# A change to a kernel

A Trainium2 kernel in raw Bass. Each change is traced through the code before it is run; then its result is given, and at the end why.

## The inputs

From the reference program:

~~~python
D_MODEL = 1024
BATCH = 1
SEQ = 256
DEPTH = 1
GDN_HEADS = 8
GDN_DK = 128
GDN_DV = 128
GDN_CONV = 4
GDN_CHUNK = 64
MLA_HEADS = 8
MLA_Q_RANK = 384
MLA_KV_RANK = 256
MLA_NOPE = 128
MLA_ROPE = 64
MLA_V = 128
ROPE_THETA = 10000.0
Q_BLOCK = 128
D_FF = 2816
FFN_CONV = 3
EPS = 1e-6
SPLIT_SIZES = (
    3 * GDN_HEADS * GDN_DK if GDN_DK == GDN_DV else 2 * GDN_HEADS * GDN_DK + GDN_HEADS * GDN_DV,
    GDN_HEADS * GDN_DV,
    GDN_HEADS,
    GDN_HEADS,
    MLA_Q_RANK,
    MLA_KV_RANK,
    MLA_ROPE,
    D_MODEL,
    D_MODEL,
)
D_IN = sum(SPLIT_SIZES)
SSD_EXPAND = 2
SSD_D_INNER = SSD_EXPAND * D_MODEL
SSD_HEAD_DIM = 64
SSD_N_HEADS = SSD_D_INNER // SSD_HEAD_DIM
SSD_N_GROUPS = 4
SSD_D_STATE = 128
SSD_CONV = 4
SSD_CHUNK = 128
SSD_CONV_DIM = SSD_D_INNER + 2 * SSD_N_GROUPS * SSD_D_STATE
ATT_HEAD_DIM = 64
ATT_N_HEADS = D_MODEL // ATT_HEAD_DIM
ATT_N_KV = 4
ATT_WINDOW = 128
ATT_BLOCK = 128
ATT_SCALE = ATT_HEAD_DIM ** -0.5
ROPE_THETA_2 = 500000.0
def setup_inputs(seed=0):
    out = dict(first_inputs(seed))
    for name, value in second_inputs(seed + 1).items():
        if name != "x":
            out[name + "_2"] = value
    return out
def setup_inputs(seed=0):
    import zlib
    import numpy as np
    out = dict(_drawn_inputs(seed))
    spreads = {}
    factors = {'mla_q_norm_g': 5.277,
     'mla_kv_norm_g': 2.962,
     'conv_b_2': 3.19,
     'ssd_norm_g_2': 3.843,
     'q_norm_g_2': 7.802,
     'k_norm_g_2': 8.0,
     'sinks_2': 52.976,
     'norm2_g_2': 2.867,
     'b_router_group_2': 7.979,
     'b_router_expert_2': 5.308}
    for name, (base, spread) in spreads.items():
        noise = np.random.default_rng([zlib.crc32(name.encode()), seed]).standard_normal(out[name].shape)
        drawn = base * np.exp(spread * noise) if base else spread * noise
        out[name] = __import__('jax').numpy.asarray(drawn.astype(out[name].dtype))
    for name, factor in factors.items():
        out[name] = (out[name] * factor).astype(out[name].dtype)
    return out
~~~

## The kernel

This version passes the check below. Parts that the changes do not touch are left out, as marked.

~~~python
from contextlib import ExitStack
import numpy as np
import concourse.bass as bass
from concourse import mybir
F32 = mybir.dt.float32
I32 = mybir.dt.int32
U32 = mybir.dt.uint32
ALU = mybir.AluOpType
ACT = mybir.ActivationFunctionType
AX = mybir.AxisListType
P = 128
SEQ = 256
TT = SEQ // P
D = 1024
KD = D // P
# ... lines 16 to 19 left out
LEVELS = 7
# ... lines 21 to 23 left out
D_FF = 2816
KF = D_FF // P
# ... lines 26 to 39 left out
assert GROUPS >= 2 * SEQ // CAP
RING = 6
SLOT = 2048
COLS = dict(norm_mix=8, conv_qkv=96, gdn_norm=1, mla_q=3, mla_kv=2, norm_ffn=8, conv_ffn=132,
# ... lines 44 to 51 stand in the diff
        out[name] = (at, n)
        at += n
    return out, at
# ... lines 55 to 60 stand in the diff
         + [("w_qkv", i, 2048) for i in (8, 9, 10, 11)] + [("w_o_mla", i, 2048) for i in range(4)]
         + [("w_gates", i, 2048) for i in range(8)] + [("w_o_gdn", i, 2048) for i in range(4)]
         + [("w_out", i, 2048) for i in range(4)]
         + [("w_up", i, 2048) for i in range(22)] + [("w_down", i, 1408) for i in range(16)]
         + [("w_xbc2", i, 2048) for i in range(12)] + [("w_z2", i, 2048) for i in range(8)]
         + [("w_att2", i, 2048) for i in range(6)] + [("w_gates2", i, 2048) for i in range(8)]
         + [("w_ssd_out2", i, 2048) for i in range(8)] + [("w_attn_out2", i, 2048) for i in range(4)]
         + [("w_out2", i, 2048) for i in range(4)])
# ... lines 69 to 74 left out
def build(nc, A, out):
    ctx = ExitStack()
    with ctx:
        sems = {}
        def S(name):
            if name not in sems:
                sems[name] = ctx.enter_context(nc.semaphore(name))
            return sems[name]
# ... lines 83 to 86 left out
        col_sb, row_sb, con_sb = sb("col_sb", [P, NCOL]), sb("row_sb", [P, NROW]), sb("con_sb", [P, NCON])
        w_ab, w_dt, w_rt = sb("w_ab", [P, KD, 16]), sb("w_dt", [P, KD, 32]), sb("w_rt", [P, KD, 72])
        pos_sb = sb("pos_sb", [P, TT], I32)
        xT, hT = sb("xT", [P, KD, SEQ]), sb("hT", [P, KD, SEQ])
        def col(name, i=0, n=1):
            at = COL_AT[name][0] + i
            return col_sb[:, at:at + n]
# ... lines 94 to 99 left out
        ident, upto, before, ones = con("ident"), con("upto"), con("before"), con("ones")
        levels = con("level").rearrange("p (s i) -> p s i", s=LEVELS)
        eps = con("eps")
# ... lines 103 to 113 left out
        sq = sb("sq", [P, 2048])
        qkvT = area(0, 24, SEQ)
        ffT = area(0, KF, SEQ)
        mergedT = area(2048, KD, SEQ)
# ... lines 118 to 149 left out
        merged2T = area(6144, KD, SEQ)
# ... lines 151 to 167 left out
        cv, rs, tmp = (scratch[:, 1024 * n:1024 * n + 1024].rearrange("p (a b) -> p a b", a=2) for n in range(3))
# ... lines 169 to 198 left out
        def bank_free(*key):
            return free_sem[number(*key) % 8]
        def used(*key):
            return number(*key) // 8 + 1
        def counter():
            seen = {}
            def nth(name, more=1):
                seen[name] = seen.get(name, 0) + more
                return seen[name]
# ... lines 208 to 212 left out
        over_slots = [hT[:, :, :].rearrange("p k t -> p (k t)"), sq[:, :], scratch[:, 0:SLOT]]
# ... lines 214 to 226 left out
        def _(pe):
# ... lines 228 to 235 left out
                unit_product.append(None)
                pe.wait_ge(landed[u % RING], 16 * (u // RING + 1))
                return ring[u % RING]
# ... lines 239 to 258 stand in the diff
                unit_read()
            def to_tokens(key, name, src):
                w = take_unit(name).rearrange("p (k n) -> p k n", k=KD)
                b = new(key)
                pe.wait_ge(bank_free(key), used(key) - 1)
                for t in range(TT):
                    for k in range(KD):
                        m = mm(b[:, t * 256:(t + 1) * 256], src[:, k, t * P:(t + 1) * P], w[:, k, :],
# ... lines 267 to 282 stand in the diff
                total = kt * units_per_tile
                for j in range(tiles):
                    for h in range(units_per_tile):
# ... lines 286 to 291 stand in the diff
                for u in range(first, len(unit_product)):
                    unit_product[u] = len(product) - 1
            def half_unit(key, name, src, j):
# ... lines 295 to 297 left out
                w = ring[(len(unit_product) - 1) % RING].rearrange("p (k n) -> p k n", k=KD)
                b = new(key[0], i, j)
                pe.wait_ge(bank_free(key[0], i, j), used(key[0], i, j) - 1)
                for k in range(KD):
# ... lines 302 to 313 stand in the diff
            pe.wait_ge(bank_free("latn"), used("latn") - 1)
            for k in range(KQ):
                mm(b[:, 0:SEQ], ones, sq[:, k * SEQ:(k + 1) * SEQ], start=(k == 0), stop=(k == KQ - 1))
            for k in range(KKV):
                m = mm(b[:, SEQ:2 * SEQ], ones, sq[:, (KQ + k) * SEQ:(KQ + k + 1) * SEQ],
# ... lines 319 to 322 left out
            mm(b[:, 0:SEQ], con("swap"), latT[:, 5, :], start=True, stop=True).then_inc(product_ready, 1)
# ... lines 324 to 326 left out
            mm(b[:, 0:PROB], upto, glog, start=True, stop=True).then_inc(product_ready, 1)
            for i in (5, 6, 7):
                to_features(("qkv", i), "w_qkv", hT)
# ... lines 330 to 351 left out
            for g in range(2):
# ... lines 353 to 355 left out
                mm(b[:, :], con("swap"), cv[:, g, :], start=True, stop=True).then_inc(product_ready, 1)
# ... lines 357 to 435 left out
            for hq in range(2):
                b = new("kt", hq)
                pe.wait_ge(bank_free("kt", hq), used("kt", hq) - 1)
# ... lines 439 to 520 left out
            for q in range(4):
                pe.wait_ge(bank_free("YT", LEVELS - 1, q), used("YT", LEVELS - 1, q))
# ... lines 523 to 531 left out
            for hq in range(2):
                pe.wait_ge(bank_free("kt", hq), used("kt", hq))
# ... lines 534 to 558 left out
            half_unit(("gates", 5), "w_gates", hT, 1)
# ... lines 560 to 572 left out
            half_unit(("gates", 6), "w_gates", hT, 0)
            half_unit(("gates", 6), "w_gates", hT, 1)
            for hp in range(4):
                pe.wait_ge(S("oa_squares"), nth("oa_squares"))
                b = new("oan", hp)
                pe.wait_ge(bank_free("oan", hp), used("oan", hp) - 1)
                mm(b[:, :], ones, sq[:, hp * 512:(hp + 1) * 512], start=True, stop=True).then_inc(product_ready, 1)
            half_unit(("gates", 7), "w_gates", hT, 0)
            half_unit(("gates", 7), "w_gates", hT, 1)
# ... lines 582 to 604 stand in the diff
            def fill2():
                key = next(fills, None)
                if key is not None:
                    to_tokens(key, "w_att2", hT)
# ... lines 609 to 611 left out
            mm(b[:, 0:64], upto, dA, start=True, stop=True).then_inc(product_ready, 1)
            for i in range(12):
                pe.wait_ge(bank_free("xbc", i), used("xbc", i))
            for c in range(TT):
                for j in range(4):
                    b = new("xt", c, j)
                    pe.wait_ge(bank_free("xt", c, j), used("xt", c, j) - 1)
                    for p in range(4):
                        m = nc.tensor.transpose(b[:, p * P:(p + 1) * P], xbcT[:, j * 4 + p, c * P:(c + 1) * P], ident)
# ... lines 621 to 623 left out
            for g in range(SSD_GROUPS):
                m = nc.tensor.transpose(b[:, g * P:(g + 1) * P], xbcT[:, 16 + g, 0:P], ident)
# ... lines 626 to 684 left out
            for j in range(4):
                b = new("qt2", j)
                pe.wait_ge(bank_free("qt2", j), used("qt2", j) - 1)
                for p in range(4):
                    tile, t = j * 2 + p // 2, p % 2
                    m = nc.tensor.transpose(b[:, p * P:(p + 1) * P], qkv_tok[:, t, tile * P:(tile + 1) * P], ident)
                m.then_inc(product_ready, 1)
            for j in range(2):
                b = new("kt2", j)
                pe.wait_ge(bank_free("kt2", j), used("kt2", j) - 1)
                for p in range(4):
                    kv, t = j * 2 + p // 2, p % 2
                    m = nc.tensor.transpose(b[:, p * P:(p + 1) * P], kdup[:, t, kv, :], ident)
# ... lines 698 to 705 left out
            def fill_gates2(h):
                if h % 3 == 1 and h < 15:
                    to_features(("gates2", 3 + h // 3), "w_gates2", hT)
# ... lines 709 to 714 left out
            for i in range(4):
                split_features(("o_ssd", i), "w_ssd_out2", ysT, 16, 1)
            for h in range(A_HEADS):
# ... lines 718 to 729 stand in the diff
                    pe.wait_ge(bank_free("h2t", t * 2 + j), used("h2t", t * 2 + j) - 1)
                    for p in range(4):
                        m = nc.tensor.transpose(b[:, p * P:(p + 1) * P], hT[:, j * 4 + p, t * P:(t + 1) * P], ident)
# ... lines 733 to 737 left out
            mm(b[:, 0:64], ones, oh[:, 0, :], start=True, stop=False)
            mm(b[:, 0:64], ones, oh[:, 1, :], start=False, stop=True)
            mm(b[:, 64:128], before, oh[:, 0, :], start=True, stop=True)
            mm(b[:, 128:192], ones, oh[:, 0, :], start=True, stop=False)
            m = mm(b[:, 128:192], before, oh[:, 1, :], start=False, stop=True)
# ... lines 743 to 746 left out
            mm(b[0:1, 0:P], rtx[:, 512:513], ident, start=True, stop=True).then_inc(product_ready, 1)
            for key, c0 in (("d_row", 384), ("g_row", 388)):
                b = new(key)
                pe.wait_ge(bank_free(key), used(key) - 1)
                for k in range(2):
                    for t in range(TT):
                        m = mm(b[:, k * SEQ + t * P:k * SEQ + (t + 1) * P],
                               rt[:, t, c0 + k:c0 + k + 1].to_broadcast([P, P]), ident, start=True, stop=True)
# ... lines 755 to 783 left out
            def turn(r, n):
# ... lines 785 to 787 left out
                nc.tensor.transpose(b[:, 0:P], hid[:, n, :], ident).then_inc(product_ready, 1)
# ... lines 789 to 846 left out
                out_of_hidden(r, 1)
            for n in range(4):
                scatter(GROUPS - 1, n)
# ... lines 850 to 865 stand in the diff
            def overflow(k, r):
                number_of = sp.value_load(be_row[0:1, r:r + 1], min_val=0, max_val=EXPERTS)
                expert_of = sp.value_load(be_row[0:1, P + r:P + r + 1], min_val=0, max_val=EXPERTS - 1)
                sp.dma_start(over_slots[k], A[KINDS[k]][bass.ds(expert_of, 1), :, :].rearrange("a p n -> (a p) n"),
                             cond=(number_of < EXPERTS)).then_inc(over_landed[k], 16)
            ring0 = 7
            for u, (name, r, e) in enumerate(EXPERT_UNITS):
                if u == 0:
                    sp.wait_ge(product_ready, made("o_swa", 0))
                elif ring0 <= u < ring0 + RING:
                    sp.wait_ge(product_ready, unit_product[U0 - RING + u - ring0] + 1)
                elif u == ring0 + RING:
                    sp.wait_ge(S("merged"), 8)
                elif u >= SLOTS:
                    if u == SLOTS:
                        sp.wait_ge(bank_free("be"), used("be"))
# ... lines 882 to 884 left out
                    sp.wait_ge(product_ready, made(READER[before_name], before_r, 1))
                    if u % OWN == (SLOTS + OWN - 1) % OWN:
                        overflow(KINDS.index(before_name), before_r + 1)
                sp.dma_start(expert_slots[u % SLOTS], A[name][e]).then_inc(expert_landed[u % SLOTS], 16)
            for u in range(len(EXPERT_UNITS), SLOTS + 3 * OWN * (GROUPS - 1), OWN):
                before_name, before_r, _ = EXPERT_UNITS[u - SLOTS]
                sp.wait_ge(product_ready, made(READER[before_name], before_r, 1))
                overflow(KINDS.index(before_name), before_r + 1)
            for n in range(4):
                sp.wait_ge(bank_free("scatter", GROUPS - 1, n), used("scatter", GROUPS - 1, n))
            sp.dma_start(out, xT[:, :, :]).then_inc(S("stored"), 16)
            sp.wait_ge(S("stored"), 16)
        @block.scalar
# ... lines 898 to 907 stand in the diff
                act.wait_ge(bank_free(key), used(key))
                A_(rs[:, 0, 0:SEQ], rs[:, 0, 0:SEQ], ACT.Exp, scale=-0.5).then_inc(S("rs_ready"), 1)
# ... lines 910 to 919 stand in the diff
            A_(sp_e, sp_t, ACT.Exp).then_inc(S("act_step"), 1)
            act.wait_ge(S("act_step"), nth("act_step"))
            A_(sp_e, sp_e, ACT.Ln, bias=ones[:, 0:1]).then_inc(S("sp_out"), 1)
            for i in range(3):
                act.wait_ge(product_ready, made("lat", i))
                A_(latT[:, 2 * i:2 * i + 2, :].rearrange("p k t -> p (k t)"), at("lat", i)[:, :],
                   ACT.Copy).then_inc(bank_free("lat", i), 1)
            for i in range(3):
                act.wait_ge(bank_free("lat", i), used("lat", i))
            A_(sq[:, 0:5 * SEQ], latT[:, 0:5, :].rearrange("p k t -> p (k t)"), ACT.Square)\
                .then_inc(S("lat_squares"), 1)
            act.wait_ge(product_ready, made("latn"))
            A_(rs[:, 0, 0:SEQ], at("latn")[:, 0:SEQ], ACT.Ln, bias=eps, scale=1.0 / Q_RANK)
            A_(rs[:, 0, SEQ:512], at("latn")[:, SEQ:512], ACT.Ln, bias=eps, scale=1.0 / KV_RANK).then_inc(bank_free("latn"), 1)
            act.wait_ge(bank_free("latn"), used("latn"))
            A_(rs[:, 0, :], rs[:, 0, :], ACT.Exp, scale=-0.5).then_inc(S("lat_root"), 1)
# ... lines 936 to 948 left out
            def silu_of(first):
                for i in range(first // 2, first // 2 + 4):
                    act.wait_ge(bank_free("qkv", i), used("qkv", i))
                part = qkvT[:, first:first + 8, :].rearrange("p k t -> p (k t)")
# ... lines 953 to 980 left out
            def attention(name, heads, out_of, sink, sc, PT, fill):
# ... lines 982 to 995 left out
                def weighed(h):
                    key = (name + "_o", h)
                    act.wait_ge(product_ready, made(key))
                    dst, src = out_of(h, at(key))
                    A_(dst, src, ACT.Copy).then_inc(bank_free(key), 1)
# ... lines 1001 to 1078 left out
            for hp in range(4):
                act.wait_ge(product_ready, made("oa", hp))
                A_(sq[:, hp * 512:(hp + 1) * 512], at(("oa", hp))[:, :], ACT.Square).then_inc(S("oa_squares"), 1)
            half_kept(6, 0)
            half_kept(6, 1)
            for hp in range(4):
# ... lines 1085 to 1087 left out
                A_(rs[:, hp % 2, :], at(("oan", hp))[:, :], ACT.Ln, bias=eps, scale=1.0 / P).then_inc(bank_free("oan", hp), 1)
                act.wait_ge(bank_free("oan", hp), used("oan", hp))
                A_(rs[:, hp % 2, :], rs[:, hp % 2, :], ACT.Exp, scale=-0.5).then_inc(S("oa_root"), 1)
            half_kept(7, 0)
            half_kept(7, 1)
            for i in range(4, 8):
                for j in range(2):
# ... lines 1095 to 1110 stand in the diff
            A_(dt_e, dt_t, ACT.Exp).then_inc(S("act_step"), 1)
            act.wait_ge(S("act_step"), nth("act_step"))
            A_(dt_e, dt_e, ACT.Ln, bias=ones[:, 0:1]).then_inc(S("dt_out"), 1)
            for i in range(12):
                act.wait_ge(S("conv"), nth("conv"))
                for j in range(2):
                    m = A_(xbcT[:, 2 * i + j, :], cv[:, i % 2, j * SEQ:(j + 1) * SEQ], ACT.Silu,
                           bias=col("conv_b", 2 * i + j))
                m.then_inc(bank_free("xbc", i), 1)
# ... lines 1120 to 1157 left out
            for n in range(8):
# ... lines 1159 to 1169 left out
                A_(sq[:, 0:512], cv[:, n % 2, :], ACT.Square, accum_out=ssq[:, n:n + 1]).then_inc(S("act_step"), 1)
                act.wait_ge(S("act_step"), nth("act_step"))
                A_(ssq[:, n:n + 1], ssq[:, n:n + 1], ACT.Ln, bias=eps, scale=1.0 / 512).then_inc(S("act_step"), 1)
# ... lines 1173 to 1176 left out
            A_(qk_sq[:, :, :], qkv_tok[:, :, 0:QK_HEADS * A_DIM], ACT.Square).then_inc(S("qk_squares"), 1)
            act.wait_ge(S("qk_sums"), nth("qk_sums"))
            A_(qk_r, qk_ss, ACT.Ln, bias=eps, scale=1.0 / A_DIM).then_inc(S("act_step"), 1)
# ... lines 1180 to 1204 left out
            for i in range(8):
                act.wait_ge(bank_free("gates2", i), used("gates2", i))
            for g in (gA, gB):
# ... lines 1208 to 1214 stand in the diff
                m = A_(rt[:, t, 72:80], rt[:, t, 0:8], ACT.Exp, bias=rt[:, t, 400:401], accum_out=rt[:, t, 401:402])
            m.then_inc(S("group_exp"), 1)
            for n in range(4):
# ... lines 1218 to 1250 left out
        def _(dve):
            nth = counter()
            v = nc.vector
            def stt(dst, a, scalar, b, op0=ALU.mult, op1=ALU.mult):
                return v.scalar_tensor_tensor(out=dst, in0=a, scalar=scalar, in1=b, op0=op0, op1=op1)
            def tt(dst, a, b, op):
                return v.tensor_tensor(dst, a, b, op)
            def mul(dst, a, b):
                return v.tensor_tensor(dst, a, b, ALU.mult)
            def add(dst, a, b):
                return v.tensor_tensor(dst, a, b, ALU.add)
            def ts(dst, a, s1, s2=None, op0=ALU.mult, op1=None):
# ... lines 1263 to 1273 stand in the diff
                    for j in range(2):
                        w = col(name, (2 * i + j) * taps + taps - 1 - s_)
                        z = at(key)[:, j * SEQ:(j + 1) * SEQ - s_]
                        o = cv[:, i % 2, j * SEQ + s_:(j + 1) * SEQ] if into is None else into[:, 2 * i + j, s_:SEQ]
                        m = ts(o, z, w) if s_ == 0 else stt(o, z, w, o, ALU.mult, ALU.add)
                    if s_ < taps - 1:
# ... lines 1280 to 1289 stand in the diff
            v3 = lambda ap: ap.rearrange("p (t n) -> p t n", t=TT)
            add(v3(z), pab[:, :, 0:8], rep(row("dt_bias"), TT, 8))
            v.tensor_copy(v3(bb), pab[:, :, 8:16]).then_inc(bank_free("ab"), 1)
# ... lines 1293 to 1297 left out
            stt(sp_t, z, 0.0, sp_e, ALU.max, ALU.add).then_inc(S("dve_step"), 1)
            dve.wait_ge(S("dve_step"), nth("dve_step"))
            stt(v3(glog), v3(sp_t), -1.0, rep(expA, TT, 8))
# ... lines 1301 to 1303 left out
            dve.wait_ge(S("late_loads"), nth("late_loads", 48))
            v.tensor_copy(pos_f, pos_sb[:, :]).then_inc(S("dve_step"), 1)
            dve.wait_ge(S("dve_step"), nth("dve_step"))
            for t in range(TT):
                m = ts(ang[:, t * 8:(t + 1) * 8], con("inv_freq"), pos_f[:, t:t + 1])
# ... lines 1309 to 1321 left out
            stt(red[:, 16:32], rnd[:, 16:32], -c1, ang, ALU.mult, ALU.add).then_inc(S("dve_step"), 1)
            dve.wait_ge(S("dve_step"), nth("dve_step"))
            stt(red, rnd, -c2, red, ALU.mult, ALU.add).then_inc(S("dve_step"), 1)
            dve.wait_ge(S("dve_step"), nth("dve_step"))
            stt(red, rnd, -c3, red, ALU.mult, ALU.add).then_inc(S("dve_step"), 1)
# ... lines 1327 to 1342 left out
            mul(tmp[:, 0, 0:SEQ], at("krot")[:, 0:SEQ], con("rope_sin")).then_inc(bank_free("krot"), 1)
# ... lines 1344 to 1350 left out
            for g in range(2):
                key = ("qrot", g)
                dve.wait_ge(product_ready, made(key))
                pair = qpeT[:, 2 * g:2 * g + 2, :]
                mul(pair, quads(cv[:, g, :], 2), rep(con("rope_cos"), 2, SEQ))
                mul(quads(tmp[:, g, :], 2), quads(at(key)[:, :], 2), rep(con("rope_sin"), 2, SEQ)).then_inc(bank_free(key), 1)
# ... lines 1357 to 1359 left out
            def attention(name, heads, scale, mask, sink, sc, fill):
                def maxima(h):
# ... lines 1362 to 1366 left out
                    stt(s_, at(key)[:, 0:384], scale, con(mask), ALU.mult, ALU.add).then_inc(bank_free(key), 1)
# ... lines 1368 to 1393 left out
            def l2_scale(first, scale):
                dve.wait_ge(S("l2_root"), nth("l2_root"))
                for i in range(4):
                    pair = qkvT[:, first + 2 * i:first + 2 * i + 2, :].rearrange("p k t -> p (k t)")
                    stt(pair, pair, scale, root2[:, i * 512:(i + 1) * 512]).then_inc(S("l2_normed"), 1)
# ... lines 1399 to 1411 left out
            for q in range(4):
                dve.wait_ge(S("decays"), nth("decays"))
                dec = quads(decay1[:, q, :])
                if q < 2:
                    v.tensor_copy(kds[:, q * 4:q * 4 + 4], dec[:, :, P - 1]).then_inc(S("dve_step"), 1)
                    dve.wait_ge(S("dve_step"), nth("dve_step"))
                    dve.wait_ge(product_ready, made("kt", q))
                    mul(kd[:, q * 4:q * 4 + 4, :], quads(at(("kt", q))[:, :]),
                                         b3(kds[:, q * 4:q * 4 + 4], 4, P)).then_inc(bank_free("kt", q), 1)
# ... lines 1421 to 1440 left out
            for q in range(4):
# ... lines 1442 to 1445 left out
                tt(TTr[:, q * 4:q * 4 + 4, :], rep(ident, 4, P), quads(BT[:, q % 2, :]), ALU.subtract).then_inc(S("dve_step"), 1)
# ... lines 1447 to 1450 left out
            def gated_mla(i):
                pair = slice(2 * i, 2 * i + 2)
# ... lines 1453 to 1455 left out
                mul(gB[:, pair, :], gB[:, pair, :], quads(at(("o_mla", i))[:, :], 2)).then_inc(bank_free("o_mla", i), 1)
            gated_mla(0)
            for s_ in range(1, LEVELS):
# ... lines 1459 to 1468 left out
                for q in range(4):
                    four = slice(q * 4, q * 4 + 4)
                    for key, dst in (("TY", T), ("YT", TTr)) if s_ < LEVELS - 1 else (("YT", TTr),):
# ... lines 1472 to 1475 left out
                        tt(dst[:, four, :], dst[:, four, :], quads(at(k)[:, :]), ALU.subtract).then_inc(bank_free(k), 1)
# ... lines 1477 to 1485 left out
            for hp in range(4):
                dve.wait_ge(S("oa_root"), nth("oa_root"))
                key, pair = ("oa", hp), oaT[:, 2 * hp:2 * hp + 2, :].rearrange("p k t -> p (k t)")
                stt(pair, at(key)[:, :], col("gdn_norm"), rs[:, hp % 2, :]).then_inc(bank_free(key), 1)
# ... lines 1490 to 1492 left out
            def gated(first, i, merged):
                pair = slice(2 * i, 2 * i + 2)
                dve.wait_ge(product_ready, made(first, i))
                mul(merged[:, pair, :], quads(at((first, i))[:, :], 2), gA[:, pair, :]).then_inc(bank_free(first, i), 1)
            def merge(second, out_, merged):
                for i in range(4):
                    pair = slice(2 * i, 2 * i + 2)
                    dve.wait_ge(product_ready, made(second, i))
                    if i >= 2:
                        dve.wait_ge(S("merged"), nth("merged"))
                    mul(quads(tmp[:, i % 2, :], 2), quads(at((second, i))[:, :], 2),
                                                gB[:, pair, :]).then_inc(bank_free(second, i), 1)
                    dve.wait_ge(bank_free(second, i), used(second, i))
                    add(merged[:, pair, :], merged[:, pair, :], quads(tmp[:, i % 2, :], 2)).then_inc(S("merged"), 1)
                dve.wait_ge(S("merged"), nth("merged", 2))
                residual(out_)
            def residual(name):
                for i in range(4):
                    pair = slice(2 * i, 2 * i + 2)
                    dve.wait_ge(product_ready, made(name, i))
                    add(xT[:, pair, :], xT[:, pair, :], quads(at((name, i))[:, :], 2)).then_inc(bank_free(name, i), 1)
            dve.wait_ge(S("gA_ready"), 1)
            for i in range(4):
                pair = slice(2 * i, 2 * i + 2)
                gated("o_gdn", i, mergedT)
                dve.wait_ge(bank_free("o_gdn", i), used("o_gdn", i))
# ... lines 1519 to 1525 stand in the diff
            for i in range(KF):
                if i >= 2:
                    dve.wait_ge(S("ff"), nth("ff"))
                conv(("up1", i), i, 3, "conv_ffn")
                if i >= 1:
# ... lines 1531 to 1538 stand in the diff
            dve.wait_ge(bank_free("dt"), used("dt"))
            ts(dt_t, dt_, -1.0).then_inc(S("dve_step"), 1)
            dve.wait_ge(S("dve_step"), nth("dve_step"))
            tt(dt_t, dt_t, dt_, ALU.min).then_inc(S("dt_in"), 1)
            dve.wait_ge(S("dt_out"), nth("dt_out"))
            stt(dt_, dt_, 0.0, dt_e, ALU.max, ALU.add).then_inc(S("dve_step"), 1)
            dve.wait_ge(S("dve_step"), nth("dve_step"))
            stt(v32(dA), v32(dt_), -1.0, rep(expA2, TT, 32)).then_inc(S("dA"), 1)
            for i in range(12):
                if i >= 2:
                    dve.wait_ge(bank_free("xbc", i - 2), used("xbc", i - 2))
                conv(("xbc", i), i, 4, "conv2")
            dve.wait_ge(bank_free("xbc", 10), used("xbc", 10))
            dve.wait_ge(bank_free("xbc", 11), used("xbc", 11))
# ... lines 1553 to 1558 left out
            def mask_rows(n):
# ... lines 1560 to 1562 left out
                add(quads(decay2[:, n % 4, :]), quads(at(("arow", n))[:, :]), rep(con("neg_late"), 4, P))\
# ... lines 1564 to 1575 left out
            def y_turned(n):
                c, g = n // 4, n % 4
                dve.wait_ge(product_ready, made("ynt", n))
                mul(ysT[:, g * 4:g * 4 + 4, c * P:(c + 1) * P], quads(at(("ynt", n))[:, :]),
                                      b3(col("ssd_norm", g * 4, 4), 4, P)).then_inc(bank_free("ynt", n), 1)
            mask_rows(0)
            mask_rows(1)
            for n in range(8):
                c, g = n // 4, n % 4
                part = slice(g * 512, (g + 1) * 512)
# ... lines 1586 to 1606 left out
                mul(by_head(y), by_head(xs_tok[:, c, part]), b3(row("d_skip")[:, g * 8:g * 8 + 8], 8, 64)).then_inc(S("dve_step"), 1)
# ... lines 1608 to 1618 left out
                mul(y, y, zs[:, c, part]).then_inc(S("yz"), 1)
# ... lines 1620 to 1662 left out
            m.then_inc(S("q_tok2"), 1)
            attention("swa", A_HEADS, ATT_SCALE, "swa_mask", True, sc2, lambda h: None)
            dve.wait_ge(S("gates2"), 2)
# ... lines 1666 to 1672 stand in the diff
            dve.wait_ge(bank_free("route"), used("route"))
            both = range(TT)
            for t in both:
# ... lines 1676 to 1689 left out
            for t in both:
                m = ts(rt[:, t, 88:96], con("iota")[:, 0:8], rt[:, t, 112:113], op0=ALU.is_equal)
# ... lines 1692 to 1762 left out
            for n in range(2, SEQ // CAP):
                stt(nblk, cnt, float(n * CAP), nblk, ALU.is_gt, ALU.add).then_inc(S("dve_step"), 1)
                dve.wait_ge(S("dve_step"), nth("dve_step"))
            v.tensor_tensor_scan(incl, ones[:, 0:64], nblk, 0.0, ALU.mult, ALU.add).then_inc(S("dve_step"), 1)
# ... lines 1767 to 1769 left out
            stt(over_add, start, float(P), con("own_base"), ALU.mult, ALU.subtract).then_inc(S("dve_step"), 1)
# ... lines 1771 to 1777 left out
            add(dest, rank, rep(con("own_base"), TT, EXPERTS)).then_inc(bank_free("counts"), 1)
# ... lines 1779 to 1784 left out
            stt(dest, block_, float(OWN * CAP), dest, ALU.mult, ALU.add).then_inc(S("dve_step"), 1)
# ... lines 1786 to 1797 left out
            ts(rtx[:, 384:448], incl, con("part")[:, 0:1], op0=ALU.is_le).then_inc(S("dve_step"), 1)
# ... lines 1799 to 1801 left out
            v.tensor_copy(be_row[:, 0:P], at("be")[0:1, 0:P])
            ts(be_row[:, P:2 * P], at("be")[0:1, 0:P], float(EXPERTS - 1), op0=ALU.min).then_inc(bank_free("be"), 1)
            for key, dst in (("d_row", d_row), ("g_row", g_row)):
                dve.wait_ge(product_ready, made(key))
                v.tensor_copy(dst[:, :, :].rearrange("p k t -> p (k t)"), at(key)[:, :]).then_inc(bank_free(key), 1)
            slot_of = rtx[:, 560:561]
            v.tensor_copy(slot_of, con("part")[:, 0:1]).then_inc(S("dve_step"), 1)
# ... lines 1809 to 1827 left out
            def scattered(r, n):
                key, part = ("scatter", r, n), slice(2 * n, 2 * n + 2)
                dve.wait_ge(product_ready, made(*key))
                add(xT[:, part, :], xT[:, part, :], quads(at(*key)[:, :], 2)).then_inc(bank_free(*key), 1)
# ... lines 1832 to 1852 left out
def constants():
# ... lines 1854 to 1871 left out
    swap = np.zeros((P, P))
# ... lines 1873 to 1887 left out
def tiles(w, kt, n):
# ... lines 1889 to 1893 left out
def lay_out(inp):
# ... lines 1895 to 1904 left out
    cols = [by_part(one("norm_mix_g")), by_part(one("conv_qkv_w")), by_part(one("gdn_norm_g")),
# ... lines 1906 to 1909 left out
    rows = [one("gdn_a_log"), one("gdn_dt_bias"), one("dt_bias_2"), one("a_log_2"), one("d_skip_2"),
# ... lines 1911 to 1915 left out
    a["w_lat"] = tiles(np.concatenate([wi[4], wi[5], wi[6], wi[6]], 1), KD, 256)
# ... lines 1917 to 1925 left out
    a["w_up"] = tiles(one("w_up").reshape(D, 2 * KF, P)[:, order].reshape(D, -1), KD, 256)
# ... lines 1927 to 1939 left out
    for name, kt in (("w_gate_e", KD), ("w_up_e", KD), ("w_down_e", 2)):
# ... lines 1941 to 1943 left out
def kernel(**inputs):
# ... lines 1945 to 1948 left out
    A = {name: nc.dram_tensor(name + "_dram", a.shape, mybir.dt.from_np(a.dtype), kind="ExternalInput").ap()
# ... lines 1950 to 1955 left out
~~~

## The check

Each version is built for the chip and then run in the instruction-level simulator with its race detector on. The run must end, and the outputs must be finite and agree with the reference within bounds. A version can fail by a data race, a semaphore race, a deadlock, NaN or inf, wrong values, a read of memory that it has not written, or a refusal by the build. The simulator fills memory that was never written with NaN and refuses most reads of bytes that still belong to an earlier tile.

## Change 1, to the kernel above

~~~diff
--- before.py
+++ after.py
@@ -44,8 +44,8 @@
             norm_final=8, norm1=8, conv2=96, conv_b=24, ssd_norm=16, norm2=8)
 ROWS = dict(a_log=8, dt_bias=8, dt_bias2=32, a_log2=32, d_skip=32, q_gain=64, k_gain=64, sinks=16,
             b_router=72)
-CONSTS = dict(ident=128, upto=128, before=128, ones=128, neg_late=128, level=LEVELS * 128, rope_cos=256,
-              rope_sin=256, swap=128, mla_mask=384, swa_mask=384, iota=128, part=2, inv_freq=8, eps=1, own_base=64)
+CONSTS = dict(ones=128, eps=1, ident=128, upto=128, before=128, neg_late=128, level=LEVELS * 128, rope_cos=256,
+              rope_sin=256, swap=128, mla_mask=384, swa_mask=384, iota=128, part=2, inv_freq=8, own_base=64)
 def offsets(sizes):
     at, out = 0, {}
     for name, n in sizes.items():
@@ -55,6 +55,7 @@
 COL_AT, NCOL = offsets(COLS)
 ROW_AT, NROW = offsets(ROWS)
 CON_AT, NCON = offsets(CONSTS)
+NFIRST = CONSTS["ones"] + CONSTS["eps"]
 UNITS = ([("w_lat", i, 2048) for i in range(3)] + [("w_qkv", i, 2048) for i in (4, 5, 6, 7)]
          + [("w_uq", i, 1536) for i in range(3)] + [("w_ukv", i, 2048) for i in range(2)]
          + [("w_qkv", i, 2048) for i in (0, 1, 2, 3)] + [("w_gates", i, 2048) for i in (8, 9, 10, 11)]
@@ -239,20 +240,30 @@
             def unit_read():
                 unit_product[-1] = len(product) - 1
             def norm_sum(key, kt=KD, src=sq):
-                pe.wait_ge(S("squares"), nth("squares"))
                 b = new(key)
                 if used(key) > 1:
                     pe.wait_ge(bank_free(key), used(key) - 1)
                 for k in range(kt):
+                    if k % 2 == 0:
+                        pe.wait_ge(S("squares"), nth("squares"))
                     m = mm(b[:, 0:SEQ], ones, src[:, k * SEQ:(k + 1) * SEQ], start=(k == 0), stop=(k == kt - 1))
                 m.then_inc(product_ready, 1)
-            def to_features(key, name, src, kt=KD):
+            def each_normed(k):
+                pe.wait_ge(S("normed"), nth("normed"))
+            def each_merged(k):
+                if k % 2 == 0:
+                    pe.wait_ge(S("merged"), nth("merged"))
+            def each_ff(k):
+                pe.wait_ge(S("ff"), nth("ff"))
+            def to_features(key, name, src, kt=KD, fresh=None):
                 w = take_unit(name)[:, 0:kt * 256].rearrange("p (k n) -> p k n", k=kt)
                 b = new(key)
                 if used(key) > 1:
                     pe.wait_ge(bank_free(key), used(key) - 1)
                 for j in range(2):
                     for k in range(kt):
+                        if fresh is not None and j == 0:
+                            fresh(k)
                         m = mm(b[:, j * SEQ:(j + 1) * SEQ], w[:, k, j * P:(j + 1) * P], src[:, k, :],
                                start=(k == 0), stop=(k == kt - 1))
                 m.then_inc(product_ready, 1)
@@ -267,16 +278,18 @@
                                start=(k == 0), stop=(k == KD - 1))
                 m.then_inc(product_ready, 1)
                 unit_read()
-            def small_tokens(key, w, n, src):
+            def small_tokens(key, w, n, src, fresh=None):
                 b = new(key)
                 if used(key) > 1:
                     pe.wait_ge(bank_free(key), used(key) - 1)
                 for t in range(TT):
                     for k in range(KD):
+                        if fresh is not None and t == 0:
+                            fresh(k)
                         m = mm(b[:, t * n:(t + 1) * n], src[:, k, t * P:(t + 1) * P], w[:, k, :],
                                start=(k == 0), stop=(k == KD - 1))
                 m.then_inc(product_ready, 1)
-            def split_features(key, name, src, kt, units_per_tile, tiles=2):
+            def split_features(key, name, src, kt, units_per_tile, tiles=2, fresh=None):
                 b = new(key)
                 pe.wait_ge(bank_free(key), used(key) - 1)
                 first = len(unit_product)
@@ -286,6 +299,8 @@
                         w = take_unit(name)[:, 0:kt * P].rearrange("p (k n) -> p k n", k=kt)
                         for k in range(kt):
                             kk = h * kt + k
+                            if fresh is not None and j == 0:
+                                fresh(kk)
                             m = mm(b[:, j * SEQ:(j + 1) * SEQ], w[:, k, :], src[:, kk, :],
                                    start=(kk == 0), stop=(kk == total - 1))
                 m.then_inc(product_ready, 1)
@@ -302,12 +317,12 @@
                     m = mm(b[:, 0:SEQ], w[:, k, j * P:(j + 1) * P], src[:, k, :], start=(k == 0), stop=(k == KD - 1))
                 m.then_inc(product_ready, 1)
                 unit_read()
-            pe.wait_ge(S("loads"), nth("loads", 16 * 4))
+            pe.wait_ge(S("ones_landed"), 16)
             norm_sum("norm_mix")
-            pe.wait_ge(S("normed"), nth("normed"))
+            for i in range(3):
+                to_features(("lat", i), "w_lat", hT, fresh=each_normed if i == 0 else None)
+            pe.wait_ge(S("loads"), nth("loads", 48))
             small_tokens("ab", w_ab, 16, hT)
-            for i in range(3):
-                to_features(("lat", i), "w_lat", hT)
             to_features(("qkv", 4), "w_qkv", hT)
             pe.wait_ge(S("lat_squares"), nth("lat_squares"))
             b = new("latn")
@@ -582,23 +597,20 @@
             pe.wait_ge(S("oa_done"), nth("oa_done", 4))
             for i in range(4):
                 to_features(("o_gdn", i), "w_o_gdn", oaT)
-            pe.wait_ge(S("merged"), nth("merged", 4))
             for i in range(4):
-                to_features(("out1", i), "w_out", mergedT)
+                to_features(("out1", i), "w_out", mergedT, fresh=each_merged if i == 0 else None)
             norm_sum("norm_ffn")
-            pe.wait_ge(S("normed"), nth("normed"))
             for i in range(KF):
-                to_features(("up1", i), "w_up", hT)
-            pe.wait_ge(S("ff"), nth("ff", KF))
+                to_features(("up1", i), "w_up", hT, fresh=each_normed if i == 0 else None)
             for i in range(4):
-                split_features(("down1", i), "w_down", ffT, KF // 2, 2)
+                split_features(("down1", i), "w_down", ffT, KF // 2, 2, fresh=each_ff if i == 0 else None)
             norm_sum("norm_final")
             norm_sum("norm1")
-            pe.wait_ge(S("normed"), nth("normed"))
-            pe.wait_ge(S("late_loads"), nth("late_loads", 48))
-            small_tokens("dt", w_dt, 32, hT)
             for i in range(12):
-                to_features(("xbc", i), "w_xbc2", hT)
+                to_features(("xbc", i), "w_xbc2", hT, fresh=each_normed if i == 0 else None)
+                if i == 0:
+                    pe.wait_ge(S("late_loads"), nth("late_loads", 48))
+                    small_tokens("dt", w_dt, 32, hT)
             for i in range(8):
                 to_tokens(("z", i), "w_z2", hT)
             fills = iter([("att2", i) for i in range(6)])
@@ -718,12 +730,10 @@
                 pe.wait_ge(bank_free("swa_o", h), used("swa_o", h))
             for i in range(4):
                 to_features(("o_swa", i), "w_attn_out2", oswT)
-            pe.wait_ge(S("merged"), nth("merged", 4))
             for i in range(4):
-                to_features(("out2", i), "w_out2", merged2T)
+                to_features(("out2", i), "w_out2", merged2T, fresh=each_merged if i == 0 else None)
             norm_sum("norm2")
-            pe.wait_ge(S("normed"), nth("normed"))
-            small_tokens("route", w_rt, 72, hT)
+            small_tokens("route", w_rt, 72, hT, fresh=each_normed)
             for t in range(TT):
                 for j in range(2):
                     b = new("h2t", t * 2 + j)
@@ -850,16 +860,20 @@
         U0 = len(UNITS)
         @block.sync
         def _(sp):
-            sp.dma_start(xT[:, :, :], A["x"]).then_inc(S("x_landed"), 16)
-            sp.dma_start(con_sb[:, :], A["consts"]).then_inc(S("loads"), 16)
-            sp.dma_start(col_sb[:, :], A["cols"]).then_inc(S("loads"), 16)
-            sp.dma_start(row_sb[:, :], A["rows"]).then_inc(S("loads"), 16)
-            sp.dma_start(w_ab[:, :, :], A["w_ab"]).then_inc(S("loads"), 16)
+            for n in range(4):
+                pair = slice(2 * n, 2 * n + 2)
+                sp.dma_start(xT[:, pair, :], A["x"][:, pair, :]).then_inc(S(f"x_landed{n}"), 16)
+                if n == 0:
+                    sp.dma_start(con_sb[:, 0:NFIRST], A["consts"][:, 0:NFIRST]).then_inc(S("ones_landed"), 16)
+            sp.dma_start(col_sb[:, :], A["cols"]).then_inc(S("cols_landed"), 16)
             for u, (name, i, n) in enumerate(UNITS):
                 if u >= RING:
                     sp.wait_ge(product_ready, unit_product[u - RING] + 1)
                 sp.dma_start(ring[u % RING][:, 0:n], A[name][i]).then_inc(landed[u % RING], 16)
                 if u == 2:
+                    sp.dma_start(row_sb[:, :], A["rows"]).then_inc(S("loads"), 16)
+                    sp.dma_start(w_ab[:, :, :], A["w_ab"]).then_inc(S("loads"), 16)
+                    sp.dma_start(con_sb[:, NFIRST:NCON], A["consts"][:, NFIRST:NCON]).then_inc(S("loads"), 16)
                     sp.dma_start(w_dt[:, :, :], A["w_dt"]).then_inc(S("late_loads"), 16)
                     sp.dma_start(w_rt[:, :, :], A["w_rt"]).then_inc(S("late_loads"), 16)
                     sp.dma_start(pos_sb[:, :], A["pos"]).then_inc(S("late_loads"), 16)
@@ -898,10 +912,11 @@
         def _(act):
             nth = counter()
             A_ = nc.scalar.activation
-            def squares_of_x(*keys):
-                for key in keys:
-                    act.wait_ge(bank_free(key), used(key))
-                A_(sq[:, :], xT[:, :, :].rearrange("p k t -> p (k t)"), ACT.Square).then_inc(S("squares"), 1)
+            def squares_of_x(ready):
+                for i in range(4):
+                    ready(i)
+                    A_(sq[:, 512 * i:512 * i + 512], xT[:, 2 * i:2 * i + 2, :].rearrange("p k t -> p (k t)"), ACT.Square)\
+                        .then_inc(S("squares"), 1)
             def root(key):
                 act.wait_ge(product_ready, made(key))
                 A_(rs[:, 0, 0:SEQ], at(key)[:, 0:SEQ], ACT.Ln, bias=eps, scale=1.0 / D).then_inc(bank_free(key), 1)
@@ -910,10 +925,10 @@
             def log_and_exp():
                 nc.scalar.preload_act_table_set("natural_log_exp_and_others")
             log_and_exp()
-            act.wait_ge(S("x_landed"), nth("x_landed", 16))
-            squares_of_x()
-            act.wait_ge(S("loads"), nth("loads", 64))
+            squares_of_x(lambda i: act.wait_ge(S(f"x_landed{i}"), 16))
+            act.wait_ge(S("ones_landed"), 16)
             root("norm_mix")
+            act.wait_ge(S("loads"), nth("loads", 48))
             act.wait_ge(S("sp_in"), nth("sp_in"))
             A_(expA, row("a_log"), ACT.Exp)
             A_(ab[:, 16:32], ab[:, 16:32], ACT.Exp, scale=-1.0)
@@ -1095,16 +1110,15 @@
                     act.wait_ge(bank_free("gates", i, j), used("gates", i, j))
             A_(flat(gA), flat(gA), ACT.Sigmoid).then_inc(S("gA_ready"), 1)
             log_and_exp()
-            squares_of_x(*[("out1", i) for i in range(4)])
+            squares_of_x(lambda i: act.wait_ge(bank_free("out1", i), used("out1", i)))
             root("norm_ffn")
             for i in range(KF):
                 act.wait_ge(S("conv"), nth("conv"))
                 A_(cv[:, i % 2, 0:SEQ], cv[:, i % 2, 0:SEQ], ACT.Silu).then_inc(bank_free("up1", i), 1)
             log_and_exp()
-            squares_of_x(*[("down1", i) for i in range(4)])
+            squares_of_x(lambda i: act.wait_ge(bank_free("down1", i), used("down1", i)))
             root("norm_final")
-            act.wait_ge(S("x_new"), nth("x_new"))
-            squares_of_x()
+            squares_of_x(lambda i: act.wait_ge(S("x_new"), nth("x_new", 2)))
             root("norm1")
             act.wait_ge(S("dt_in"), nth("dt_in"))
             A_(expA2, row("a_log2"), ACT.Exp)
@@ -1208,7 +1222,7 @@
                 A_(g[:, :, :].rearrange("p k t -> p (k t)"), g[:, :, :].rearrange("p k t -> p (k t)"), ACT.Sigmoid)\
                     .then_inc(S("gates2"), 1)
             log_and_exp()
-            squares_of_x(*[("out2", i) for i in range(4)])
+            squares_of_x(lambda i: act.wait_ge(bank_free("out2", i), used("out2", i)))
             root("norm2")
             act.wait_ge(S("group_max"), nth("group_max"))
             for t in range(TT):
@@ -1263,11 +1277,10 @@
                 if op1 is None:
                     return v.tensor_scalar(dst, a, s1, None, op0)
                 return v.tensor_scalar(dst, a, s1, s2, op0, op1)
-            def norm(gain, dst):
+            def norm(gain, dst, done):
                 dve.wait_ge(S("rs_ready"), nth("rs_ready"))
                 for k in range(KD):
-                    m = stt(dst[:, k, :], xT[:, k, :], col(gain, k), rs[:, 0, 0:SEQ])
-                return m
+                    stt(dst[:, k, :], xT[:, k, :], col(gain, k), rs[:, 0, 0:SEQ]).then_inc(S(done), 1)
             def conv(key, i, taps, name, into=None):
                 dve.wait_ge(product_ready, made(key))
                 for s_ in range(taps):
@@ -1280,10 +1293,11 @@
                         m.then_inc(S("dve_step"), 1)
                         dve.wait_ge(S("dve_step"), nth("dve_step"))
                 m.then_inc(S("conv") if into is None else bank_free(*key), 1)
-            dve.wait_ge(S("x_landed"), nth("x_landed", 16))
-            dve.wait_ge(S("loads"), nth("loads", 64))
-            m = norm("norm_mix", hT)
-            m.then_inc(S("normed"), 1)
+            for n in range(4):
+                dve.wait_ge(S(f"x_landed{n}"), 16)
+            dve.wait_ge(S("cols_landed"), 16)
+            norm("norm_mix", hT, "normed")
+            dve.wait_ge(S("loads"), nth("loads", 48))
             dve.wait_ge(product_ready, made("ab"))
             pab = at("ab")[:, 0:32].rearrange("p (t n) -> p t n", t=TT)
             z, bb = ab[:, 0:16], ab[:, 16:32]
@@ -1519,7 +1533,7 @@
                 add(mergedT[:, pair, :], mergedT[:, pair, :], gB[:, pair, :]).then_inc(S("merged"), 1)
             dve.wait_ge(S("merged"), nth("merged", 4))
             residual("out1")
-            norm("norm_ffn", hT).then_inc(S("normed"), 1)
+            norm("norm_ffn", hT, "normed")
             def ffn_product(i):
                 dve.wait_ge(bank_free("up1", i), used("up1", i))
                 mul(ffT[:, i, :], cv[:, i % 2, 0:SEQ], cv[:, i % 2, SEQ:512]).then_inc(S("ff"), 1)
@@ -1531,8 +1545,8 @@
                     ffn_product(i - 1)
             ffn_product(KF - 1)
             residual("down1")
-            norm("norm_final", xT).then_inc(S("x_new"), 1)
-            norm("norm1", hT).then_inc(S("normed"), 1)
+            norm("norm_final", xT, "x_new")
+            norm("norm1", hT, "normed")
             dve.wait_ge(product_ready, made("dt"))
             v32 = lambda ap: ap.rearrange("p (t n) -> p t n", t=TT)
             add(v32(dt_), v32(at("dt")[:, 0:64]), rep(row("dt_bias2"), TT, 32)).then_inc(bank_free("dt"), 1)
@@ -1666,7 +1680,7 @@
             for i in range(4):
                 gated("o_ssd", i, merged2T)
             merge("o_swa", "out2", merged2T)
-            norm("norm2", hT).then_inc(S("normed"), 1)
+            norm("norm2", hT, "normed")
             dve.wait_ge(product_ready, made("route"))
             add(rt[:, :, 0:72], at("route")[:, 0:144].rearrange("p (t n) -> p t n", t=TT),
                                     rep(row("b_router"), TT, 72)).then_inc(bank_free("route"), 1)
~~~

### Trace

1. The diff, in order.
   - CONSTS is reordered: `ones` at 0 and `eps` at 128 come first. `NFIRST` = 128 + 1 = 129.
   - `norm_sum` waits on `squares` inside its k loop. New hooks are `each_normed`, `each_merged` and `each_ff`, with `fresh` arguments on `to_features`, `small_tokens` and `split_features`.
   - PE start: waits `ones_landed` 16, runs `lat` 0..2, then waits `loads` 48, then runs `ab`.
   - PE at out1, up1, down1, xbc, dt, out2 and route: bulk waits become per-tile waits, and `dt` moves behind `("xbc", 0)`.
   - sync: x goes in four DMAs on `x_landed0..3`, consts in two, cols on `cols_landed`; rows, w_ab and the rest of consts follow unit 2.
   - ACT: squares come in four pieces of 512 columns.
   - DVE: `norm` increments per k; `x_new` and `normed` rise by 8 for each norm.

2. Consts. `con(...)` addresses by name through CON_AT, so the device side follows the new order. `con_sb[:, 0:NFIRST]` covers columns 0..128, exactly `ones` and `eps`. The remaining DMA covers 129..NCON. Does the host array follow the same order? The body of `constants()` is left out, so the printed lines neither show nor deny it.

3. Start of the kernel, readers against writers.
   - PE reads `ones` after `pe.wait_ge(S("ones_landed"), 16)`.
   - ACT reads `eps` in `root` after its own wait for 16.
   - DVE reads `col(gain, k)` after `cols_landed` 16, and xT after all four `x_landed` waits.
   - ACT piece i waits `x_landed{i}` 16 before reading pair i, the same slice that DMA n = i writes.
   - `row("a_log")` on ACT, `row("dt_bias")` on DVE and `w_ab` on PE follow `loads` 48, which is three DMAs at 16. ACT reads `col("conv_b")` only behind `conv`, a DVE increment that comes after DVE saw `cols_landed`.

   The Trainium skill on DMA says that only a full count shows landing, and that two DMAs sharing a semaphore confuse partial counts. Each early semaphore here has one DMA, and `loads` is waited for its whole total, so no partial count is used.

4. Can the start stall? sync issues the later loads at `u == 2`, and `u >= RING` first holds at u = 6, so nothing blocks them. PE runs norm_mix (product 0), lat 0..2 (1..3), then ab (4): five different banks, first use. ACT waits `sp_in`, which needs ab; PE reaches ab without any ACT lat copy. The cycle that the reorder might have formed is absent.

5. `squares` counts. ACT gives four increments per call. `norm_sum` with kt = 8 waits at k = 0, 2, 4, 6, so for norm_mix values 1, 2, 3, 4. Value 1 covers sq columns 0..511, which are k = 0 and 1; value 4 covers 1536..2047, k = 6 and 7. For norm_ffn the values are 5..8. Is sq overwritten under a reader? The next squares come after ACT's `root`, which waits `product_ready` of the preceding sum; the Trainium skill says MATMULs complete in program order, so all eight reads are over.

6. `normed`. Norms are norm_mix, norm_ffn, norm1 and norm2, each adding 8. PE waits eight times for each: lat 0 at j == 0 (1..8), up1 0 (9..16), xbc 0 (17..24), route at t == 0 (25..32). At k the increment k + 1 has `hT[:, k, :]` finished. j = 1 and t = 1 come after all eight. `dt` follows xbc 0, so its hT reads are covered. VectorE is strict FIFO per the Trainium skill, so the counts cannot arrive out of order. Does DVE write hT while an old PE reader remains? Each norm waits `rs_ready`, behind a norm sum that follows the earlier hT matmuls on PE.

7. `x_new`. norm_final writes xT in place with eight increments. `nth("x_new", 2)` gives 2, 4, 6, 8 for pairs 0..3: value 2 means k = 0 and 1 are written. ACT reads that pair while DVE writes higher k, separate bytes. Root norm1 overwrites `rs[:, 0, 0:SEQ]`; could norm_final still read it? ACT has by then waited for 8, which ends norm_final. DVE norm1 reads xT after `rs_ready`, hence also after all eight writes.

8. Residual pieces. For out1, piece i waits `bank_free("out1", i)`, incremented by the add that writes xT pair i. The four products hold consecutive numbers, therefore different banks. Pair 0 is squared while DVE adds pair 1: disjoint. down1 and out2 use the same lines. rs is not written until all four squares feed the sum.

9. `merged`. First section: one increment per pair, PE waits 1..4 at k = 0, 2, 4, 6. Second, inside `merge`: `add(merged[:, pair, :], ...)` increments in pair order, and PE waits 5..8. Both match pair k // 2. DVE's own waits total four in each section and stay unchanged; sync still waits 8.

10. `ff`. down1 0 has kt = 11 and two units per tile, so at j == 0 kk runs 0..10 then 11..21: 22 waits, equal to KF. `ffn_product(i)` increments after writing `ffT[:, i, :]`; kk = 0 waits 1, kk = 21 waits 22. down1 0 takes its bank before ff ends, but that bank's previous user is eight products back, up1 14, freed by ACT without help from down1. No cycle forms. ffT overlaps mergedT; its writes follow up1 matmuls, which come after out1 in PE order.

11. dt after xbc 0. With norm1 as product n, xbc 0 is n + 1, dt n + 2, xbc 1 n + 3. DVE handles dt before conv xbc 0; PE has issued both before it needs xbc 0's bank again at n + 9. `late_loads` 48 is waited before w_dt is read, and the three DMAs were issued at u = 2. Bank counts derive from product numbers, which follow the new PE order by `new`, so at/used/made agree on every engine.

12. Operands and shapes. `A["x"][:, pair, :]` matches the 3-D destination that the whole copy filled. Slices are fp32 aligned, and Square, `stt` and the matmuls keep their memories. A wait in the middle of an accumulation leaves the bank's flags alone, and j = 1 starts after j = 0 has finished.

13. Forecast. No faulty order or count appears in the printed lines. The riskiest new access is ACT squaring xT pairs while norm_final writes them; `nth("x_new", 2)` closes it. The remaining doubt is the unseen host order of constants and any unseen user of a changed semaphore. The version is expected to pass.

Verdict before the run: it passes the check (chance of passing: 83 in 100).

### Result

The version passed the check.

## Why change 1 passed

A near version failed with a semaphore race:

~~~text
SemaphoreRace: Activation (I-11291) waits for semaphore $162 x_landed >= 16, which can be met by SP (I-8583) (incremented it to 16) and also by SP (I-8587) (incremented it to 64): on hardware the wait may pass after either.
~~~

From that version to this one:

~~~diff
--- before.py
+++ after.py
@@ -318,5 +318,5 @@
                 m.then_inc(product_ready, 1)
                 unit_read()
-            pe.wait_ge(S("loads"), nth("loads", 16))
+            pe.wait_ge(S("ones_landed"), 16)
             norm_sum("norm_mix")
             for i in range(3):
@@ -863,7 +863,7 @@
             for n in range(4):
                 pair = slice(2 * n, 2 * n + 2)
-                sp.dma_start(xT[:, pair, :], A["x"][:, pair, :]).then_inc(S("x_landed"), 16)
+                sp.dma_start(xT[:, pair, :], A["x"][:, pair, :]).then_inc(S(f"x_landed{n}"), 16)
                 if n == 0:
-                    sp.dma_start(con_sb[:, 0:NFIRST], A["consts"][:, 0:NFIRST]).then_inc(S("loads"), 16)
+                    sp.dma_start(con_sb[:, 0:NFIRST], A["consts"][:, 0:NFIRST]).then_inc(S("ones_landed"), 16)
             sp.dma_start(col_sb[:, :], A["cols"]).then_inc(S("cols_landed"), 16)
             for u, (name, i, n) in enumerate(UNITS):
@@ -926,6 +926,6 @@
                 nc.scalar.preload_act_table_set("natural_log_exp_and_others")
             log_and_exp()
-            squares_of_x(lambda i: act.wait_ge(S("x_landed"), nth("x_landed", 16)))
-            act.wait_ge(S("loads"), nth("loads", 16))
+            squares_of_x(lambda i: act.wait_ge(S(f"x_landed{i}"), 16))
+            act.wait_ge(S("ones_landed"), 16)
             root("norm_mix")
             act.wait_ge(S("loads"), nth("loads", 48))
@@ -1294,8 +1294,9 @@
                         dve.wait_ge(S("dve_step"), nth("dve_step"))
                 m.then_inc(S("conv") if into is None else bank_free(*key), 1)
-            dve.wait_ge(S("x_landed"), nth("x_landed", 64))
+            for n in range(4):
+                dve.wait_ge(S(f"x_landed{n}"), 16)
             dve.wait_ge(S("cols_landed"), 16)
             norm("norm_mix", hT, "normed")
-            dve.wait_ge(S("loads"), nth("loads", 64))
+            dve.wait_ge(S("loads"), nth("loads", 48))
             dve.wait_ge(product_ready, made("ab"))
             pab = at("ab")[:, 0:32].rearrange("p (t n) -> p t n", t=TT)
~~~

The weakest place is the split load of x. `Activation` squares pair i while later pairs may still be in flight, so its wait must mean that DMA i itself has landed, whatever the other three have done. In the passing version sync writes `.then_inc(S(f"x_landed{n}"), 16)` and ACT waits `squares_of_x(lambda i: act.wait_ge(S(f"x_landed{i}"), 16))`: one DMA per semaphore, waited for in full.

The near version put all four DMAs on `x_landed` and waited `nth("x_landed", 16)`. Its message says that `x_landed >= 16` can be met by `I-8583`, which takes it to 16, and also by `I-8587`, which takes it to 64. Four increments of 16 give that 64. The message proves the ambiguous wait. The Trainium skill's DMA page explains the chip side: a DMA's engines finish independently, so the completions of a later DMA can fill the count of an earlier one, and stale data on trn2 is reported for that pattern. This agrees with the message; the near version on a chip was not run.

The new partial counts `squares`, `normed`, `merged`, `ff` and `x_new` are shared as well. Each is raised by a single compute engine, in the order in which the tiles are written, and the printed waits count in that same order. They differ from DMA completions in this respect.

The trace in hindsight. The forecast was right. Step 3 decided it: it saw one DMA behind each early semaphore and a full-total wait on `loads`, and cited the shared-semaphore rule, which is the near version's fault. Steps 5 to 10 recount correctly: `squares` 1..4 then 5..8, `normed` up to 32, `x_new` 2, 4, 6, 8, `merged` 1..8, and 22 `ff` waits. Step 2 left the host order of the constants open, since the body of `constants()` is not printed, and step 12 took the layout of `A["x"]` from the old whole copy. The agreement of the outputs settles both for this run.

To carry over. When one load is split into several DMAs so that a consumer can start on the first piece, check that each piece waited for separately has its own semaphore, or that the DMAs its wait does not count are ordered after that wait or after the increments it counts. A running count on a semaphore shared by DMAs in flight together does not say which DMA has landed, short of the full total.
